# A change to a kernel

A Trainium2 kernel in Tile. Each change is traced through the code before it is run; then its result is given, and at the end why.

## The inputs

From the reference program:

~~~python
D_MODEL = 2048
BATCH = 1
SEQ = 256
DEPTH = 1
HEAD_DIM = 64
N_Q_HEADS = 16
N_KV_HEADS = 2
GQA_GROUP = N_Q_HEADS // N_KV_HEADS
ATTN_WIDTH = N_Q_HEADS * HEAD_DIM
KV_WIDTH = N_KV_HEADS * HEAD_DIM
WINDOW = 128
BLOCK = 128
MIX_WIDTH = D_MODEL
CONV_WIDTH = MIX_WIDTH - ATTN_WIDTH
CONV_GROUP_SIZE = 64
N_CONV_GROUPS = CONV_WIDTH // CONV_GROUP_SIZE
CONV_KERNEL = 31
IN_WIDTH = ATTN_WIDTH + 2 * KV_WIDTH + 2 * CONV_WIDTH
D_FF = 5632
LN_EPS = 1e-5
DEEPNORM_ALPHA = (2.0 * DEPTH) ** 0.25
DEEPNORM_BETA = (8.0 * DEPTH) ** -0.25
ATTN_SCALE = 1.0 / math.sqrt(HEAD_DIM)
kernel_name = "hymba_swa_sink_conformer_conv_macaron_deepnorm"
_drawn_inputs = setup_inputs
def setup_inputs(seed: int = 0) -> dict:
    key = jax.random.key(seed)
    ks = jax.random.split(key, 24)
    L = DEPTH
    nrm = lambda k, shape, s: jax.random.normal(k, shape, jnp.float32) * s
    gain = lambda k, n: 1.0 + nrm(k, (L, n), 0.02)
    return {
        "x": nrm(ks[0], (BATCH, SEQ, D_MODEL), 1.0),
        "ffn1_w_gate": nrm(ks[1], (L, D_MODEL, D_FF), D_MODEL ** -0.5),
        "ffn1_w_up": nrm(ks[2], (L, D_MODEL, D_FF), D_MODEL ** -0.5),
        "ffn1_w_down": nrm(ks[3], (L, D_FF, D_MODEL), D_FF ** -0.5 * DEEPNORM_BETA),
        "ln1_g": gain(ks[4], D_MODEL),
        "ln1_b": nrm(ks[5], (L, D_MODEL), 0.02),
        "w_in": nrm(ks[6], (L, D_MODEL, IN_WIDTH), D_MODEL ** -0.5),
        "b_in": nrm(ks[7], (L, IN_WIDTH), 0.02),
        "attn_sinks": nrm(ks[8], (L, N_Q_HEADS), 0.5),
        "conv_dw_w": nrm(ks[9], (L, CONV_KERNEL, CONV_WIDTH), CONV_KERNEL ** -0.5),
        "conv_dw_b": nrm(ks[10], (L, CONV_WIDTH), 0.02),
        "conv_ln_g": gain(ks[11], CONV_WIDTH),
        "conv_ln_b": nrm(ks[12], (L, CONV_WIDTH), 0.02),
        "w_out": nrm(ks[13], (L, MIX_WIDTH, D_MODEL), MIX_WIDTH ** -0.5 * DEEPNORM_BETA),
        "b_out": nrm(ks[14], (L, D_MODEL), 0.02),
        "ln2_g": gain(ks[15], D_MODEL),
        "ln2_b": nrm(ks[16], (L, D_MODEL), 0.02),
        "ffn2_w_gate": nrm(ks[17], (L, D_MODEL, D_FF), D_MODEL ** -0.5),
        "ffn2_w_up": nrm(ks[18], (L, D_MODEL, D_FF), D_MODEL ** -0.5),
        "ffn2_w_down": nrm(ks[19], (L, D_FF, D_MODEL), D_FF ** -0.5 * DEEPNORM_BETA),
        "ln3_g": gain(ks[20], D_MODEL),
        "ln3_b": nrm(ks[21], (L, D_MODEL), 0.02),
    }
def setup_inputs(seed=0):
    import zlib
    import numpy as np
    out = dict(_drawn_inputs(seed))
    spreads = {}
    factors = {'ln1_g': 2.81,
     'b_in': 6.866,
     'attn_sinks': 48.72,
     'conv_dw_b': 6.252,
     'conv_ln_g': 102.507,
     'conv_ln_b': 102.192,
     'b_out': 29.601,
     'ln2_g': 2.712,
     'ln2_b': 2.874,
     'ln3_g': 23.669,
     'ln3_b': 22.844,
     'ln1_b': 5.714}
    for name, (base, spread) in spreads.items():
        noise = np.random.default_rng([zlib.crc32(name.encode()), seed]).standard_normal(out[name].shape)
        drawn = base * np.exp(spread * noise) if base else spread * noise
        out[name] = __import__('jax').numpy.asarray(drawn.astype(out[name].dtype))
    for name, factor in factors.items():
        out[name] = (out[name] * factor).astype(out[name].dtype)
    return out
~~~

## The kernel

This version passes the check below. Parts that the changes do not touch are left out, as marked.

~~~python
import math
from contextlib import ExitStack
import concourse.bass as bass
import concourse.tile as tile
from concourse import mybir
from concourse._compat import with_exitstack
from concourse.masks import make_identity
F32 = mybir.dt.float32
F32R = mybir.dt.float32r
BF16 = mybir.dt.bfloat16
I32 = mybir.dt.int32
AF = mybir.ActivationFunctionType
ALU = mybir.AluOpType
AX = mybir.AxisListType
PSUM = bass.MemoryType.PSUM
P = 128
D = 2048
S = 256
DFF = 5632
KT = D // P
JT = DFF // P
JA = 24
JG = 2
NC_ = D // 512
HD = 64
NT = 8
CK = 31
ALPHA = 2.0 ** 0.25
SCALE = 1.0 / math.sqrt(HD)
EPS = 1e-5
NEG = -1e30
RSQRT_SEED = float(0x5F3759DF)
RAW_BUFS = 4
RING = 8
LEAD = 7
SKEW = 6
BEHIND = 7
LAST = 8
BC = 6
ORDER = "ccqqccqqccqqcc"
CAP = 1.6
FILL = 4.0
CONV_AT = (1, 3, 1)
HB = 5
TURNS = 4
WARM = 15
POOL_FIRST = (2, 3)
POOL_SPLITS = range(8, 76)
ZB = 5
LN_AT = (
# ... lines 51 to 53 left out
ATT = ((1, 1, 3, 3, 6, 8, 9), (1, 2, 4, 4, 6, 8, 9))
ENGINES = {getattr(mybir.EngineType, e) for e in ("PE", "DVE", "Activation", "Pool", "SP")}
class Steps:
    def __init__(self, nc, pool, sources, head, pooled, xT, x_raw, xcat):
        self.nc, self.pool, self.sources, self.head, self.pooled = nc, pool, sources, head, pooled
        self.xT, self.x_raw, self.xcat = xT, x_raw, xcat
        self.loaded = self.open = self.whole = self.done = self.used = self.now = 0
        self.jobs, self.ready = [], {}
        self.later, self.background, self.backlog = [], None, 0.0
        self.most = len(sources)
        n = KT // 2
        self.order = [g * n + t for t in range(TURNS) for g in range(2)]
        self.order += [g * n + t for g in range(2) for t in range(TURNS, n)]
    def get_x(self, k0, nk):
        k = slice(k0, k0 + nk)
        src = self.xT[k0 // 2].rearrange("p (k n) -> p k n", k=2)
        self.nc.sync.dma_start(self.x_raw[:, k], src)
        self.jobs.append((None, self.x_raw[:, k], self.xcat[:, k]))
    def get(self, raw, n, at, width):
        src = self.sources[n][:, at : at + width] if n >= 4 else self.head[n, at // 512]
        self.nc.sync.dma_start(raw[:, at : at + width], src)
        self.jobs.append((n, raw[:, at : at + width], at))
    def raw(self):
        n = self.loaded
        self.loaded += 1
        self.open += 1
        return self.pool.tile([P, 1024], F32, tag="raw", name=f"raw{n}", bufs=RAW_BUFS)
    def load(self):
        while self.open < RAW_BUFS and self.loaded < len(self.sources):
            n = self.loaded
            if n < 4:
                raws = [self.raw(), self.raw()]
                self.get_x(n, 2)
                for q in range(2):
                    for i in range(2):
                        self.get(raws[i], n + i, q * 512, 512)
                self.jobs += [("free", None, None)] * 2
                continue
            raw = self.raw()
            if n < len(self.order) and self.order[n] < KT // 2:
                self.get_x(2 * self.order[n], 2)
            self.get(raw, n, 0, 1024)
            self.jobs.append(("free", None, None))
    def split(self):
        nc = self.nc
        n, raw, at = self.jobs.pop(0)
        if n is None:
            nc.scalar.copy(at[:, :, 0, :], raw)
            nc.vector.tensor_tensor(out=at[:, :, 1, :], in0=raw, in1=at[:, :, 0, :].bitcast(F32), op=ALU.subtract)
        else:
            if n not in self.ready:
                self.ready[n] = [
                    self.pool.tile([P, 1024], F32R, tag=t, name=f"{t}{n}", bufs=RING) for t in ("hi", "lo")
                ]
            cols = slice(at, at + raw.shape[1])
            hi, lo = (t[:, cols] for t in self.ready[n])
            nc.scalar.copy(hi, raw)
            eng = nc.gpsimd if n in self.pooled else nc.vector
            eng.tensor_tensor(out=lo, in0=raw, in1=hi.bitcast(F32), op=ALU.subtract)
            if eng is nc.vector:
                self.vector(1.16, 1.3)
            if cols.stop == 1024:
                self.whole = n + 1
        while self.jobs and self.jobs[0][0] == "free":
            self.jobs.pop(0)
            self.open -= 1
            self.load()
    def ahead(self, most):
        while most > 0 and self.jobs:
            n = self.jobs[0][0]
            if n is not None and n >= min(self.used + LEAD, self.done + RING, self.most):
                break
            self.split()
            most -= 1
    def take(self):
        n = self.used
        self.used += 1
        while n >= self.whole:
            self.split()
        return self.ready.pop(n)
    def release(self):
        self.done += 1
    def until(self, n=None):
        self.most = len(self.sources) if n is None else self.used + n
    def at(self, delay, work, after=False):
        self.later.append((self.now + delay, after, work))
    def vector(self, us, ready=0.0):
        self.backlog = max(self.backlog, ready) + us
    def tensor(self, us):
        self.backlog = max(0.0, self.backlog - us)
    def tick(self, us):
        self.tensor(us)
        if self.background is not None:
            self.background()
    def step(self, us=2.6):
        self.now += 1
        self.tensor(us)
        for after in (False, True):
            due = [x for x in self.later if x[0] <= self.now and x[1] == after]
            self.later = [x for x in self.later if not (x[0] <= self.now and x[1] == after)]
            for x in due:
                x[2]()
            if not after:
                self.ahead(2)
        if self.background is not None:
            self.background()
@with_exitstack
# ... lines 161 to 163 left out
):
    nc = tc.nc
    const = ctx.enter_context(tc.tile_pool(name="const", bufs=1))
    small = ctx.enter_context(tc.tile_pool(name="small", bufs=4))
    wpool = ctx.enter_context(tc.tile_pool(name="wpool", bufs=1))
    act = ctx.enter_context(tc.tile_pool(name="act", bufs=1))
    psA = ctx.enter_context(tc.tile_pool(name="psA", bufs=2, space=PSUM))
    psB, psC = (ctx.enter_context(tc.tile_pool(name=n, bufs=2, space=PSUM)) for n in ("psB", "psC"))
    xcat = act.tile([P, KT, 2, S], F32R, tag="xcat", name="xcat0")
    sources = []
    def add_ffn(wu, wd):
        for j0, j1 in ((0, JA), (JA, JT)):
            for g in range(j0 // JG, j1 // JG):
                sources.extend(wu[g, q, h] for q in range(4) for h in range(2))
            for c in range(NC_):
                sources.extend(wd[c, g, h] for g in range(j0 // 4, j1 // 4) for h in range(2))
    add_ffn(wu1, wd1)
    first = len(sources)
    sources.extend(win[i, h] for i in range(26) for h in range(2))
    for half in (0, 1):
        for c in range(NC_):
            sources.extend(wout[c, 2 * half + g, h] for g in range(2) for h in range(2))
    second = len(sources)
    add_ffn(wu2, wd2)
    pooled = {first + i for i in POOL_SPLITS}
    for n in (first, second):
        pooled |= {n + i for i in POOL_FIRST}
    pooled.add(second + BEHIND - 1)
    xt = act.tile([P, 2, D], F32, tag="xt", name="xt")
    st = Steps(nc, wpool, sources, head, pooled, xT, xt.rearrange("p b (k n) -> p (b k) n", n=S), xcat)
    st.load()
    ones = act.tile([P, 1024], BF16, tag="z", name="ones", bufs=ZB)
    nc.vector.memset(ones[:, :256], 1.0)
    idle = psA.tile([P, 2, 512], F32, tag="gu", name="idle")
    for _ in range(WARM):
        nc.tensor.matmul(idle[:, 0, :256], ones[:, :P], ones[:, :256], start=True, stop=True)
    ident = const.tile([P, P], F32, name="ident")
    make_identity(nc, ident)
    mask = const.tile([P, 3 * P], BF16, name="mask")
    nc.gpsimd.memset(mask, 0.0)
    for lo_, base, mult, step in ((0, 0, 1, -1), (P, -1, -1, 1), (2 * P, 0, 1, -1)):
# ... lines 205 to 208 left out
    bias = const.tile([P, 26], F32, name="bias")
    cw_sb = const.tile([P, NT, CK], F32, name="cw_sb")
    cp_sb = const.tile([P, 3, NT], F32, name="cp_sb")
    psink = const.tile([P, NT, 2, 2], F32, name="psink")
    nsink = const.tile([P, NT, 2, 2], F32, name="nsink")
    def load_constants():
        nc.sync.dma_start(bias, b_in)
        nc.sync.dma_start(cw_sb, cw)
        nc.sync.dma_start(cp_sb, cpar)
        nc.sync.dma_start(
            psink, sinks.rearrange("t b h -> (t b h)").partition_broadcast(P).rearrange("p (t b h) -> p t b h", t=NT, b=2)
        )
        nc.gpsimd.tensor_scalar(out=nsink, in0=psink, scalar1=-1.0, scalar2=None, op0=ALU.mult)
        nc.gpsimd.tensor_scalar(out=bias[:, 18:], in0=bias[:, 18:], scalar1=0.5, scalar2=None, op0=ALU.mult)
        nc.gpsimd.tensor_scalar(out=cw_sb, in0=cw_sb, scalar1=0.5, scalar2=None, op0=ALU.mult)
    def load_tokens(b):
        nc.sync.dma_start(xt[:, b], x[b * P : (b + 1) * P, :])
        st.at(4, lambda: nc.scalar.mul(xt[:, b], xt[:, b], ALPHA))
    def row_chunk(r, c, name):
        t = act.tile([P, 512], F32, tag="bc", name=name, bufs=BC)
        nc.sync.dma_start(t, rows[r, c * 512 : (c + 1) * 512].partition_broadcast(P))
        return t
    waiting = []
    def settle():
        if waiting:
            waiting.pop(0)()
    def evacuate(ps, b, c, factor, stats, stay=False, at=0):
        width = ps.shape[1]
        x_ = xt[:, b, c * 512 + at : c * 512 + at + width]
        y = ps if stay else x_
        nc.vector.scalar_tensor_tensor(out=y, in0=ps, scalar=factor, in1=x_, op0=ALU.mult, op1=ALU.add)
        st.vector(0.66, 0.3)
        if stats is not None:
            settle()
            w = 512 * NC_ // stats[b].shape[1]
            for g in range(0, width, w):
                nc.vector.bn_stats(out=stats[b][:, (512 * c + at + g) // w, :], in_=y[:, g : g + w])
    def new_stats(name, parts=1):
        tiles = [small.tile([P, NC_ * (1 + b), 6], F32, tag=f"st{b}", name=f"{name}{b}", bufs=1) for b in range(2)]
        return [t[:, : NC_ * (parts if b else 1)] for b, t in enumerate(tiles)]
    def rsqrt(var, y, between=()):
        v = small.tile([P, 1], F32, tag="rs_v", name="rs_v")
        w = small.tile([P, 1], F32, tag="rs_w", name="rs_w")
        t = small.tile([P, 1], F32, tag="rs_t", name="rs_t")
# ... lines 253 to 263 left out
    def norm_to_features(b, stats, par, gcol, xc):
# ... lines 265 to 267 left out
        def turn(c):
            if c % 2 == 0:
                tps.append(psA.tile([P, 2, 4, P], F32, tag="gu", name=f"tp{b}_{c}"))
            tp = tps[c // 2][:, c % 2]
            for k in range(4):
                nc.tensor.transpose(tp[:, k], zs[c][:, k * P : (k + 1) * P], ident)
        def scale(c):
            tp = tps[c // 2][:, c % 2]
            k4, cols = slice(4 * c, 4 * c + 4), slice(b * P, (b + 1) * P)
            full = zs[c].rearrange("p (k n) -> p k n", k=4)
            for k in range(4):
                g, be = (lnp[:, gcol + n, 4 * c + k : 4 * c + k + 1] for n in range(2))
                nc.scalar.activation(full[:, k], tp[:, k], AF.Identity, scale=g, bias=be)
            nc.scalar.copy(xc[:, k4, 0, cols], full)
            waiting.append(lambda: nc.vector.tensor_tensor(
                out=xc[:, k4, 1, cols], in0=full, in1=xc[:, k4, 0, cols].bitcast(F32), op=ALU.subtract
            ))
        def centre(c):
            zs[c] = act.tile([P, 512], F32, tag="z", name=f"z{b}_{c}", bufs=ZB)
            nc.vector.scalar_tensor_tensor(
                out=zs[c], in0=xt[:, b, c * 512 : (c + 1) * 512], scalar=mv[:, 0:1],
                in1=rp.to_broadcast([P, 512]), op0=ALU.subtract, op1=ALU.mult,
            )
# ... lines 291 to 295 left out
        rp = (psB, psC)[b].tile([P, 512], F32, tag="acc", name=f"rp{b}")[:, 0:1]
        nc.vector.tensor_copy(rp, r)
        for at, plan in LN_AT[b].items():
            at += behind - SKEW if b == 1 and at >= SKEW else 0
            for late, names in enumerate(plan.split("|")):
                for name in names.split():
                    work = lambda part=parts[name[0]], c=int(name[1:] or 0): part(c)
                    work() if at == 0 else st.at(at, work, late == 1)
    def residuals(par, row, more, eng, start, every):
        def scale():
            for b in range(2):
                nc.vector.tensor_scalar(
                    out=par[:, b, 3:4], in0=par[:, b, 2:3], scalar1=ALPHA, scalar2=None, op0=ALU.mult
                )
                nc.vector.tensor_scalar(
                    out=par[:, b, 1:2], in0=par[:, b, 0:1], scalar1=par[:, b, 3:4], scalar2=-1.0,
                    op0=ALU.mult, op1=ALU.mult,
                )
# ... lines 314 to 316 left out
            def get(c=c, at=at):
                g, be = row_chunk(row, c, f"rg{row}_{c}"), row_chunk(row + 1, c, f"rb{row}_{c}")
                bo = row_chunk(more, c, f"ro{row}_{c}") if more is not None else None
                ys = [xt[:, b, c * 512 : (c + 1) * 512] for b in range(2)]
                work = [lambda: nc.scalar.mul(be, be, ALPHA)]
                if more is not None:
                    work.append(lambda: eng.tensor_tensor(out=be, in0=be, in1=bo, op=ALU.add))
                for b in range(2):
                    work.append(lambda b=b: nc.scalar.activation(
                        ys[b], ys[b], AF.Identity, scale=par[:, b, 3:4], bias=par[:, b, 1:2]
                    ))
                    work.append(lambda b=b: eng.tensor_tensor(out=ys[b], in0=ys[b], in1=g, op=ALU.mult))
                    work.append(lambda b=b: eng.tensor_tensor(out=ys[b], in0=ys[b], in1=be, op=ALU.add))
                for n, x_ in enumerate(work):
                    st.at(5 + n, x_, True)
            st.at(at, get, True)
    def norm_to_rows(b, stats, par, gb, store, kept):
        mv, r = par[:, b, 0:2], par[:, b, 2:3]
        ys = [xt[:, b, c * 512 : (c + 1) * 512] for c in range(NC_)]
        ins = [kept.get((b, c), [ys[c]]) for c in range(NC_)]
        nc.vector.bn_aggr(out=mv, in_=stats[b].rearrange("p c s -> p (c s)"))
        def parts(c):
            at = 0
            for y in ins[c]:
                yield y, slice(at, at + y.shape[1])
                at += y.shape[1]
        def scaled(c):
            for y, cols in parts(c):
                nc.vector.scalar_tensor_tensor(
                    out=y, in0=y, scalar=mv[:, 0:1], in1=gb[c][0][:, cols], op0=ALU.subtract, op1=ALU.mult
                )
        def last(c):
            for y, cols in parts(c):
                nc.vector.scalar_tensor_tensor(
                    out=ys[c][:, cols], in0=y, scalar=r, in1=gb[c][1][:, cols], op0=ALU.mult, op1=ALU.add
                )
            store(b, c, ys[c], nc.sync)
# ... lines 354 to 356 left out
        else:
            s = small.tile([P, 1], F32, tag="rs_v", name="rs_s")
            w = small.tile([P, 1], F32, tag="rs_w", name="rs_w")
            t = small.tile([P, 1], F32, tag="rs_t", name="rs_t")
            y = small.tile([P, 1], F32, tag="rs_y", name="rs_y")
# ... lines 362 to 374 left out
        else:
# ... lines 376 to 378 left out
            store(b, 0, ys[0], nc.scalar)
    def mm3(ps, s_hi, s_lo, m_hi, m_lo, start, stop):
        nc.tensor.matmul(ps, s_hi, m_hi, start=start, stop=False)
        nc.tensor.matmul(ps, s_hi, m_lo, start=False, stop=False)
        nc.tensor.matmul(ps, s_lo, m_hi, start=False, stop=stop)
    def token_mm(ps, lhs, k0, t, nk, b, w):
        for q in range(2):
            k = 2 * t + q
            at = (slice(None), k0 + k, slice(b * P, (b + 1) * P))
            n = slice(q * 512, (q + 1) * 512)
            mm3(ps, lhs[0][at], lhs[1][at], w[0][:, n], w[1][:, n], k == 0, k == nk - 1)
    def token_mm_part(ps, lhs, t, nk, b, w, low):
        for q in range(2):
            k = 2 * t + q
            at = (slice(None), k, slice(b * P, (b + 1) * P))
            n = slice(q * 512, (q + 1) * 512)
            if low:
                nc.tensor.matmul(ps, lhs[1][at], w[0][:, n], start=False, stop=k == nk - 1)
            else:
                nc.tensor.matmul(ps, lhs[0][at], w[0][:, n], start=k == 0, stop=False)
                nc.tensor.matmul(ps, lhs[0][at], w[1][:, n], start=False, stop=False)
    def token_group(xc, skew):
        lhs = (xc[:, :, 0, :], xc[:, :, 1, :])
        ps = [(psB, psC)[b].tile([P, 512], F32, tag="acc", name=f"grp{b}") for b in range(2)]
        held = []
# ... lines 404 to 424 left out
    def first_groups(xc, done):
        lhs = (xc[:, :, 0, :], xc[:, :, 1, :])
        both = [[p.tile([P, 512], F32, tag="acc", name=f"grp{b}") for b, p in enumerate((psB, psC))]]
        gu = psA.tile([P, 2, 512], F32, tag="gu", name="grp")
        both.append([gu[:, 0], gu[:, 1]])
        n = 0
        while n < len(st.order):
            if n < 2 * TURNS:
                w = [st.take(), st.take()]
                t = st.order[n]
                for q in range(2):
                    for g in range(2):
                        if n + q == 0:
                            begin(both[g], lhs, w[g])
                            continue
                        for b in range(2):
                            k = 2 * t + q
                            at = (slice(None), k, slice(b * P, (b + 1) * P))
                            cols = slice(q * 512, (q + 1) * 512)
                            mm3(both[g][b], lhs[0][at], lhs[1][at], w[g][0][:, cols], w[g][1][:, cols], False, False)
                    if q == 0:
                        st.tick(2.72)
                for g in range(2):
                    st.release()
                    st.step(1.36)
                n += 2
                continue
            g, t = divmod(st.order[n], KT // 2)
            w = st.take()
            for b in range(2):
                token_mm(both[g][b], lhs, 0, t, KT, b, w)
            st.release()
            st.step()
            if t == KT // 2 - 1:
                done(g, both[g])
            n += 1
    def begin(ps, lhs, w):
        for i, (x_, y) in enumerate(((0, 0), (1, 0), (0, 1))):
            for b in range(2):
                nc.tensor.matmul(
                    ps[b], lhs[x_][:, 0, b * P : (b + 1) * P], w[y][:, :512], start=i == 0, stop=False
                )
    def tokens_by_pairs(lhs, k0, nk, factor):
        half = nk // 2
        for c in range(NC_):
            sums = [psB.tile([P, 512], F32, tag="acc", name=f"acc{b}") for b in range(2)]
# ... lines 471 to 484 left out
    def tokens_by(lhs, k0, nk, factor, stats, finish, kept=None, lag=0):
        half = nk // 2
        order = [(c, t) for c in range(NC_) for t in range(half)]
        skew = 0 if finish is None else SKEW if kept is None else LAST
        held, sums, halves = [], {}, []
        for n, (c, t) in enumerate(order):
            if t == 0:
                sums[c] = [psB.tile([P, 512], F32, tag="acc", name="acc0")]
                if kept is not None and c in (1, 2):
                    gu = psA.tile([P, 2, 512], F32, tag="gu", name="acc1")
                    sums[c].append(gu[:, 0])
                    halves.append(gu[:, 1, :256])
                else:
                    sums[c].append(psC.tile([P, 512], F32, tag="acc", name="acc1"))
                if kept is not None and c > 0:
                    kept[1, c] = [sums[c][1]] if c < NC_ - 1 else halves
            w = st.take()
            token_mm(sums[c][0], lhs, k0, t, nk, 0, w)
            if t == half - 1:
                evacuate(sums[c][0], 0, c, factor, stats)
            held.append((c, t, w))
            behind = lag if n < half - 1 else 0 if n < len(order) - skew else len(order)
            while len(held) > behind:
                c1, t1, w1 = held.pop(0)
                token_mm(sums[c1][1], lhs, k0, t1, nk, 1, w1)
                st.release()
            if t == half - 1 and not held:
                evacuate(sums[c][1], 1, c, factor, stats, kept is not None and c > 0)
            if n == len(order) - 1 and skew:
                finish(0)
            st.step()
        for n, (c, t, w) in enumerate(held):
            if kept is not None and n == skew - 2:
                for h, ps in enumerate(halves):
                    for _, t, w in held[n:]:
                        for q in range(2):
                            k = 2 * t + q
                            at = (slice(None), k0 + k, slice(P, 2 * P))
                            m = slice(q * 512 + h * 256, q * 512 + (h + 1) * 256)
                            mm3(ps, lhs[0][at], lhs[1][at], w[0][:, m], w[1][:, m], k == nk - 4, k == nk - 1)
                    evacuate(ps, 1, c, factor, stats, True, h * 256)
                for _ in range(2):
                    st.release()
                finish(1)
                break
            ends = kept is not None and n == skew - 3
            token_mm(sums[c][1], lhs, k0, t, 2 * t + 2 if ends else nk, 1, w)
            if ends:
                evacuate(sums[c][1], 1, c, factor, None)
            st.release()
            if t == half - 1:
                evacuate(sums[c][1], 1, c, factor, stats, kept is not None and c > 0)
            if n == skew - 1:
                finish(1)
            st.step()
    def ffn(xc, tag, skew, begun, prepare, finish, kept=None):
        with tc.tile_pool(name=f"ffn{tag}", bufs=2) as pool:
            for part, (j0, j1) in enumerate(((0, JA), (JA, JT))):
                n = j1 - j0
                hh = pool.tile([P, JA, S], F32R, tag="hh", name=f"hh{part}", bufs=1)
                hl = pool.tile([P, JA, S], F32R, tag="hl", name=f"hl{part}", bufs=1)
                def group(j, ps, hh=hh, hl=hl):
                    ht = pool.tile([P, 2, JG * P], F32, tag="ht", name="ht")
                    hf = pool.tile([P, JG, S], F32, tag="hf", name="hf")
                    for b in range(2):
                        sl = pool.tile([P, JG * P], F32, tag="sl", name="sl")
                        nc.scalar.activation(sl, ps[b][:, : JG * P], AF.Silu)
                        nc.vector.tensor_tensor(out=ht[:, b], in0=sl, in1=ps[b][:, JG * P :], op=ALU.mult)
                    def turn(f):
                        for t in range(4):
                            src = ht[32 * t : 32 * t + 32].rearrange("p b (j f n) -> p f b j n", j=JG, n=32)
                            dst = hf[32 * f : 32 * f + 32].rearrange("p j (b t n) -> p t b j n", b=2, n=32)
                            nc.vector.transpose(dst[:, t], src[:, f])
                    def split():
                        js = slice(j, j + JG)
                        nc.scalar.copy(hh[:, js], hf)
                        nc.vector.tensor_tensor(out=hl[:, js], in0=hf, in1=hh[:, js].bitcast(F32), op=ALU.subtract)
                    for f in range(4):
                        st.at(1 + f, lambda f=f: turn(f), True)
                    st.at(5, split, True)
                j = 0
                if xc is xcat and part == 0:
                    first_groups(xc, lambda g, ps: group(g * JG, ps))
                    begun()
                    j = 2 * JG
                while j < n:
                    first = part == 0 and j == 0
                    group(j, token_group(xc, skew if first else 0))
                    if first:
                        begun()
                    j += JG
                if part == 1:
                    prepare(pool)
                stats = new_stats(f"st{tag}", 1 if kept is None else 2) if part == 1 else None
                tokens_by((hh, hl), 0, n, 0.5, stats, (lambda b: finish(b, stats)) if part == 1 else None,
                          kept if part == 1 else None)
    def params(name):
        return small.tile([P, 2, 4], F32, tag=name, name=name, bufs=1)
    lnp = const.tile([P, 4, KT], F32, name="lnp")
    const.tile([P, 40], F32, name="fill")
    def begun1():
        load_constants()
        nc.sync.dma_start(lnp, ln_cols)
        for b in range(2):
            st.at(8 + 4 * b, lambda b=b: load_tokens(b))
    x1 = act.tile([P, KT, 2, S], F32R, tag="xcat", name="xcat1")
    par1, par2, par3 = params("par1"), params("par2"), params("par3")
    ffn(xcat, "1", 0, begun1, lambda pool: None, lambda b, s: norm_to_features(b, s, par1, 0, x1))
    x2 = mixer(tc, nc, locals())
    rows3, kept = [], {}
    eps = small.tile([P, 1], F32, tag="eps", name="eps", bufs=1)
    nc.gpsimd.memset(eps, EPS)
    def prepare3(pool):
        nc.scalar.activation(small.tile([P, 1], F32, tag="rs_v", name="rs_s"), eps, AF.Sqrt)
        for c in range(NC_):
            g = pool.tile([P, 512], F32, tag="g3", name=f"g3{c}", bufs=NC_)
            nc.sync.dma_start(g, rows[5, c * 512 : (c + 1) * 512].partition_broadcast(P))
            rows3.append((g, row_chunk(6, c, f"b3{c}")))
    def store(b, c, y, queue):
        queue.dma_start(out[b * P : (b + 1) * P, c * 512 : (c + 1) * 512], y)
    ffn(
        x2, "2", BEHIND, lambda: residuals(par2, 3, None, nc.vector, 4, 6), prepare3,
        lambda b, s: norm_to_rows(b, s, par3, rows3, store, kept), kept,
    )
def mixer(tc, nc, env):
    act, small, st = env["act"], env["small"], env["st"]
    psA, psB, psC = env["psA"], env["psB"], env["psC"]
    xt, x1, mm3, tokens_by = env["xt"], env["x1"], env["mm3"], env["tokens_by"]
    bias, cw_sb, cp_sb, nsink, psink = (env[k] for k in ("bias", "cw_sb", "cp_sb", "nsink", "psink"))
    ident, mask = env["ident"], env["mask"]
    blk = [slice(b * P, (b + 1) * P) for b in range(2)]
    with tc.tile_pool(name="mix", bufs=1) as pool:
        mh = pool.tile([P, 2 * NT, S], F32R, name="mh")
        ml = pool.tile([P, 2 * NT, S], F32R, name="ml")
        cv = pool.tile([P, NT, S], F32, name="cv")
        bk = act.tile([P, 512], F32, tag="bc", name="bk", bufs=BC)
        nc.sync.dma_start(bk, env["b_tok"].partition_broadcast(P))
        grp = env["token_group"](x1, SKEW)
        kvq = pool.tile([P, 2, 512], F32, name="kvq")
        kT = pool.tile([P, S], F32, name="kT")
        qTs = {t: pool.tile([P, S], F32, tag="qT", name="qT", bufs=3) for t in range(2)}
# ... lines 626 to 628 left out
        def turn_first():
            tq = psA.tile([P, 2, 512], F32, tag="gu", name="tq")
# ... lines 631 to 659 left out
        def joined(ps, out, bias_col=None):
            part = pool.tile([P, S], F32, tag="sg", name="part", bufs=2)
            nc.scalar.copy(part, ps[:, S:])
            taps(FILL)
            if bias_col is None:
                nc.vector.tensor_tensor(out=out, in0=ps[:, :S], in1=part, op=ALU.add)
            else:
                nc.vector.scalar_tensor_tensor(
                    out=out, in0=ps[:, :S], scalar=bias_col, in1=part, op0=ALU.add, op1=ALU.add
                )
            st.vector(0.45, 0.9)
        hcs = [pool.tile([P, CK - 1 + S], F32, name=f"hc{i}") for i in range(HB)]
# ... lines 672 to 674 left out
        def start(lane, i, hc, taps_, ends):
            acc = psC.tile([P, 512], F32, tag="acc", name="conv")[:, :S]
            last = len(taps_) - 1 if ends else None
            lane.extend((k, n == 0, n == last, i, hc, acc) for n, k in enumerate(taps_))
            return acc
        def fill(lane, other):
            if todo:
                i, hc = todo.pop(0)
                starts.append(i)
                start(lane, i, hc, range(CK), True)
            elif len(starts) == NT and len(other) > 3:
                half = [x_[0] for x_ in other[:-1]][len(other) // 2 :]
                i, hc = other[0][3:5]
                other[:] = [x_ for x_ in other if x_[0] not in half]
                acc = start(lane, i, hc, half, False)
                starts.append(lambda: nc.vector.tensor_tensor(out=cv[:, i], in0=acc, in1=cv[:, i], op=ALU.add))
        def taps(cap=CAP):
            for lane, other in zip(lanes, lanes[::-1]):
                if not lane:
                    fill(lane, other)
            active = [lane for lane in lanes if lane]
            while active and st.backlog < cap:
                for lane in active:
                    tap(*lane.pop(0))
                st.vector((0.52, 0.82)[len(active) - 1])
                active = [lane for lane in active if lane]
            if not any(lanes) and len(starts) > NT:
                starts.pop()()
        def tap(k, first, last, i, hc, acc):
            out, x_, w = cv[:, i] if last else acc, hc[:, k : k + S], cw_sb[:, i, k : k + 1]
            if not first:
                nc.vector.scalar_tensor_tensor(out=out, in0=x_, scalar=w, in1=acc, op0=ALU.mult, op1=ALU.add)
            elif k == 0:
                nc.vector.tensor_scalar(
                    out=out, in0=x_, scalar1=w, scalar2=cp_sb[:, 0, i : i + 1], op0=ALU.mult, op1=ALU.add
                )
            else:
                nc.vector.tensor_scalar(out=out, in0=x_, scalar1=w, scalar2=None, op0=ALU.mult)
        def gate(i, ps):
            sg = pool.tile([P, S], F32, tag="sg", name="sg", bufs=2)
            joined(ps, ps[:, :S])
            nc.scalar.activation(sg, ps[:, :S], AF.Tanh, bias=bias[:, 18 + i : 19 + i], scale=0.5)
            return sg
        def glu(i, ps, sg):
            hc = hcs[i % HB]
            joined(ps, ps[:, :S], bias[:, 10 + i : 11 + i])
            nc.vector.scalar_tensor_tensor(
                out=hc[:, CK - 1 :], in0=sg, scalar=1.0, in1=ps[:, :S], op0=ALU.add, op1=ALU.mult
            )
            st.vector(0.42)
            todo.append((i, hc))
        spans = [slice(0, P), slice(P, 3 * P)]
        def attend(i):
            qT = qTs.pop(i)
            sc = psA.tile([P, 2, 512], F32, tag="gu", name="sc")
# ... lines 730 to 735 left out
            nm = small.tile([P, 2, 2], F32, tag="nm", name="nm")
            sm = small.tile([P, 2, 2], F32, tag="sm", name="sm")
            pr = pool.tile([P, 2, 3 * P], F32, tag="pr", name="pr", bufs=2)
            pT = pool.tile([P, 2, 3 * P], F32, tag="pT", name="pT", bufs=2)
# ... lines 740 to 756 left out
            def exps():
                for h in range(2):
                    for b in range(2):
                        nc.scalar.activation(
                            pr[:, h, spans[b]], sc[:, h, spans[b]], AF.Exp, bias=nm[:, b, h : h + 1], scale=SCALE,
                            accum_out=sm[:, b, h : h + 1],
                        )
                nc.scalar.activation(se, sk, AF.Exp)
            def shares():
                nc.vector.tensor_tensor(out=sm, in0=se, in1=sm, op=ALU.add)
                nc.vector.reciprocal(sm, sm)
                st.vector(0.4, 0.5)
            def divide():
                for h in range(2):
                    for b in range(2):
                        nc.scalar.mul(pr[:, h, spans[b]], pr[:, h, spans[b]], sm[:, b, h : h + 1])
            def turn():
                tp = psA.tile([P, 2, 512], F32, tag="gu", name="tp")
                for h in range(2):
                    for n in range(3):
                        nc.tensor.transpose(
                            tp[:, h, n * P : (n + 1) * P], pr[:, h, n * P : (n + 1) * P], ident
                        )
                nc.scalar.copy(pT, tp[:, :, : 3 * P])
                st.tensor(0.7)
                tps.append(tp)
            def values():
                o = tps[0][:, :, 3 * P :]
                st.tensor(0.9)
                rows = [slice(h * HD, (h + 1) * HD) for h in range(2)]
                for n, (ob, vb, start, stop) in enumerate(((0, 0, True, True), (1, 0, True, False), (1, 1, False, True))):
                    for h, r in enumerate(rows):
                        nc.tensor.matmul(o[r, ob], v[vb][:, r], pT[:, h, n * P : (n + 1) * P], start=start, stop=stop)
            def keep():
                o = tps[0][:, :, 3 * P :]
                m = [x_[:, i].rearrange("p (b n) -> p b n", b=2) for x_ in (mh, ml)]
                nc.scalar.copy(m[0], o)
                nc.vector.tensor_tensor(out=m[1], in0=o, in1=m[0].bitcast(F32), op=ALU.subtract)
                st.vector(0.4, 1.0)
# ... lines 796 to 799 left out
        st.background = taps
        nconv, nq = 0, 2
        for kind in ORDER:
            ps = psB.tile([P, 512], F32, tag="acc", name=f"in_{kind}")
            features(ps)
            if kind == "c":
                sg = gate(nconv, ps)
                st.step(1.13)
                ps = psB.tile([P, 512], F32, tag="acc", name="in_a")
# ... lines 809 to 811 left out
            else:
                qTs[nq] = pool.tile([P, S], F32, tag="qT", name="qT", bufs=3)
# ... lines 814 to 819 left out
        def channel_norm(b):
            tk = psA.tile([P, 2, 512], F32, tag="gu", name="tk")
            cst = small.tile([P, 2, 6], F32, tag="cst", name="cst")
            mv = small.tile([P, 2], F32, tag="mv", name=f"cmv{b}")
            r = small.tile([P, 1], F32, tag="cr", name=f"cr{b}")
# ... lines 825 to 828 left out
            def normed():
                for c in range(2):
                    nc.vector.bn_stats(out=cst[:, c], in_=tk[:, c])
                nc.vector.bn_aggr(out=mv, in_=cst.rearrange("p c s -> p (c s)"))
                env["rsqrt"](mv[:, 1:2], r)
                for c in range(2):
                    nc.vector.tensor_scalar(
                        out=cv[:, 4 * c : 4 * c + 4, blk[b]], in0=tk[:, c].rearrange("p (i n) -> p i n", i=4),
                        scalar1=mv[:, 0:1], scalar2=r, op0=ALU.subtract, op1=ALU.mult,
                    )
            def swish():
                zt = psA.tile([P, 2, 512], F32, tag="gu", name="zt")
                for i in range(NT):
                    nc.tensor.transpose(zt[:, i // 4, (i % 4) * P : (i % 4 + 1) * P], cv[:, i, blk[b]], ident)
                for c in range(2):
                    sw = act.tile([P, 4, P], F32, tag="z", name="sw", bufs=ZB)
# ... lines 845 to 855 left out
        def conv_end():
            if any(lanes) or todo:
                return taps()
            st.background = None
            channel_norm(0)
            st.at(CONV_AT[2], lambda: channel_norm(1))
        st.background = conv_end
# ... lines 863 to 867 left out
        stats = env["new_stats"]("stm")
        x2 = act.tile([P, KT, 2, S], F32R, tag="xcat", name="xcat2")
# ... lines 870 to 873 left out
def _layout(inputs):
    import numpy as np
    f = {k: np.asarray(v) for k, v in inputs.items()}
    x = f["x"][0]
    def cols(w, n):
        return halves(w.reshape(KT, P, n, P).transpose(2, 1, 0, 3).reshape(n, P, KT * P))
    def halves(w):
        return w.reshape(w.shape[:-1] + (2, 1024)).swapaxes(-2, -3)
    def rows_of(w):
        n = w.shape[0] // (4 * P)
        m = w.shape[1] // 512
        return w.reshape(n, 4, P, m, 512).transpose(3, 0, 2, 1, 4).reshape(m, n, P, 2048)
    def steps_of(w):
        return halves(rows_of(w))
    def up(g, u):
        both = [w.reshape(D, JT // JG, 1, JG * P) for w in (g, u)]
        return steps_of(np.concatenate(both, axis=2).reshape(D, 2 * DFF))
# ... lines 891 to 896 left out
    for kind in ORDER:
# ... lines 898 to 931 left out
def kernel(**inputs):
# ... lines 933 to 937 left out
    for name, a in _layout(inputs).items():
        a = np.ascontiguousarray(a)
        arrays[f"in_{name}"] = a
        args.append(nc.dram_tensor(f"in_{name}", a.shape, mybir.dt.from_np(a.dtype), kind="ExternalInput").ap())
    args.append(nc.dram_tensor("out_0", (S, D), F32, kind="ExternalOutput").ap())
# ... lines 943 to 948 left out
~~~

## The check

Each version is built for the chip and then run in the instruction-level simulator with its race detector on. The run must end, and the outputs must be finite and agree with the reference within bounds. A version can fail by a data race, a semaphore race, a deadlock, NaN or inf, wrong values, a read of memory that it has not written, or a refusal by the build. The simulator fills memory that was never written with NaN and refuses most reads of bytes that still belong to an earlier tile. Tile gives a tile its slot at its first write; tiles of one tag take their slots in the order in which the code first writes them, while other ready work may be reordered; a deadlock over slots is found when the kernel is built. The race detector takes semaphore waits and drains, with what follows from them, as order. Queue order serves between TensorE's matmuls and transposes, except in the row-tile case below; on another engine it does not order a compute instruction's write after an earlier compute instruction's read, whatever the distance. It also counts as data races, when nothing orders them, two engines on one PSUM bank and 32-partition quadrant, reads included; two matmuls from different row tiles of one tiling mode into one bank and quadrant; and two Pool instructions in which different Q7 cores both read or both write the same 16 partitions, the cores being counted from each operand's start partition. A wait on an engine's compute instruction covers its earlier compute instructions. Most reads of SBUF or PSUM bytes last written under another tensor's name are refused, padding included.

## Change 1, to the kernel above

~~~diff
--- before.py
+++ after.py
@@ -19,7 +19,9 @@
 DFF = 5632
 KT = D // P
 JT = DFF // P
-JA = 24
+PARTS = ((0, 16), (16, 32), (32, 44))
+KINDS = ("SSCSSCSC", "SSCSSCSC", None)
+BLOCKS = {"S": 7, "C": 4}
 JG = 2
 NC_ = D // 512
 HD = 64
@@ -57,7 +59,7 @@
     def __init__(self, nc, pool, sources, head, pooled, xT, x_raw, xcat):
         self.nc, self.pool, self.sources, self.head, self.pooled = nc, pool, sources, head, pooled
         self.xT, self.x_raw, self.xcat = xT, x_raw, xcat
-        self.loaded = self.open = self.whole = self.done = self.used = self.now = 0
+        self.loaded = self.open = self.opened = self.whole = self.done = self.used = self.now = 0
         self.jobs, self.ready = [], {}
         self.later, self.background, self.backlog = [], None, 0.0
         self.most = len(sources)
@@ -89,15 +91,62 @@
                         self.get(raws[i], n + i, q * 512, 512)
                 self.jobs += [("free", None, None)] * 2
                 continue
+            if isinstance(self.sources[n], tuple):
+                if self.opened == 2:
+                    return
+                self.load_set(n)
+                continue
             raw = self.raw()
             if n < len(self.order) and self.order[n] < KT // 2:
                 self.get_x(2 * self.order[n], 2)
             self.get(raw, n, 0, 1024)
             self.jobs.append(("free", None, None))
+    def load_set(self, n):
+        raws = [self.raw(), self.extra.tile([P, 1024], F32, tag="rawx", name=f"rawx{n}", bufs=2)]
+        self.opened += 1
+        self.loaded += 3
+        for raw, src in zip(raws, self.sources[n][0]):
+            self.nc.sync.dma_start(raw, src)
+        self.jobs += [(n + i, raws, work) for i, work in ((0, self.plain), (1, self.sums), (1, self.second), (2, self.third), (3, self.fourth))]
+    def pair(self, n):
+        self.ready[n] = [self.pool.tile([P, 1024], F32R, tag=t, name=f"{t}{n}", bufs=RING) for t in ("hi", "lo")]
+        return self.ready[n]
+    def parted(self, n, raw, eng, us):
+        hi, lo = (t[:, : raw.shape[1]] for t in self.pair(n))
+        self.nc.scalar.copy(hi, raw)
+        eng.tensor_tensor(out=lo, in0=raw, in1=hi.bitcast(F32), op=ALU.subtract)
+        if eng is self.nc.vector:
+            self.vector(us, 1.3)
+        self.whole = n + 1
+    def plain(self, n, raws):
+        self.parted(n, raws[0], self.nc.gpsimd, 0)
+    def sums(self, n, raws):
+        a, b = ([r[:, :512], r[:, 512:]] for r in raws)
+        t = self.extra.tile([P, 1024], F32, tag="sum", name=f"sum{n}", bufs=1)
+        self.sum = t
+        sub = self.nc.vector.tensor_tensor
+        sub(out=t[:, :512], in0=b[0], in1=a[0], op=ALU.subtract)
+        sub(out=b[0], in0=b[1], in1=b[0], op=ALU.subtract)
+        sub(out=t[:, 512:], in0=b[1], in1=t[:, :512], op=ALU.subtract)
+        self.vector(2.07, 0.3)
+    def second(self, n, raws):
+        self.parted(n, raws[1], self.nc.vector, 1.16)
+        self.opened -= 1
+    def third(self, n, raws):
+        self.parted(n, self.sum, self.nc.vector, 1.16)
+    def fourth(self, n, raws):
+        a = raws[0][:, 512:]
+        self.nc.vector.tensor_tensor(out=a, in0=a, in1=self.sum[:, 512:], op=ALU.subtract)
+        self.vector(0.69, 0.3)
+        self.parted(n, a, self.nc.gpsimd, 0)
+        self.open -= 1
     def split(self):
         nc = self.nc
         n, raw, at = self.jobs.pop(0)
-        if n is None:
+        if callable(at):
+            at(n, raw)
+            self.load()
+        elif n is None:
             nc.scalar.copy(at[:, :, 0, :], raw)
             nc.vector.tensor_tensor(out=at[:, :, 1, :], in0=raw, in1=at[:, :, 0, :].bitcast(F32), op=ALU.subtract)
         else:
@@ -172,11 +221,17 @@
     xcat = act.tile([P, KT, 2, S], F32R, tag="xcat", name="xcat0")
     sources = []
     def add_ffn(wu, wd):
-        for j0, j1 in ((0, JA), (JA, JT)):
+        for (j0, j1), kinds in zip(PARTS, KINDS):
             for g in range(j0 // JG, j1 // JG):
                 sources.extend(wu[g, q, h] for q in range(4) for h in range(2))
-            for c in range(NC_):
-                sources.extend(wd[c, g, h] for g in range(j0 // 4, j1 // 4) for h in range(2))
+            pairs = [divmod(t, 2) for t in range(j0 // 2, j1 // 2)]
+            if kinds is None:
+                sources.extend(wd[c, g, h] for c in range(NC_) for g, h in pairs)
+                continue
+            for c in range(0, NC_, 2):
+                for kind, (g, h) in zip(kinds, pairs):
+                    both = (wd[c, g, h], wd[c + 1, g, h])
+                    sources.extend(both if kind == "C" else [(both, i) for i in range(4)])
     add_ffn(wu1, wd1)
     first = len(sources)
     sources.extend(win[i, h] for i in range(26) for h in range(2))
@@ -537,15 +592,93 @@
             if n == skew - 1:
                 finish(1)
             st.step()
+    def by_sums(hh, hl, kinds, factor):
+        firsts = [sum(BLOCKS[k] for k in kinds[:t]) for t in range(len(kinds))]
+        final = kinds.rindex("S")
+        for c in range(0, NC_, 2):
+            one, seven = (p.tile([P, 512], F32, tag="acc", name="sum") for p in (psB, psC))
+            mid = psA.tile([P, 2, 512], F32, tag="gu", name="sum")
+            two, four = (p.tile([P, 512], F32, tag="acc", name="sum") for p in (psB, psC))
+            end = psA.tile([P, 2, 512], F32, tag="gu", name="sum")
+            bank = {1: one, 7: seven, 5: mid[:, 0], 6: mid[:, 1], 2: two, 4: four, 3: end[:, 0], 0: end[:, 1]}
+            uses = {k: kinds.count("S") for k in (1, 5, 6, 7)}
+            uses |= {k: kinds.count("S") + 2 * kinds.count("C") for k in (2, 3, 4)} | {0: 2 * kinds.count("C")}
+            left = dict(uses)
+            ys = {(i, j): xt[:, 1 - i, (c + j) * 512 : (c + j + 1) * 512] for i in range(2) for j in range(2)}
+            tmp = {}
+            def product(k, block, w, half):
+                cols = slice(half * 512, (half + 1) * 512)
+                left[k] -= 1
+                mm3(
+                    bank[k], hh[:, block], hl[:, block], w[0][:, cols], w[1][:, cols],
+                    left[k] == uses[k] - 1, left[k] == 0,
+                )
+            def add(out, k, other):
+                nc.vector.scalar_tensor_tensor(
+                    out=out, in0=bank[k], scalar=factor, in1=other, op0=ALU.mult, op1=ALU.add
+                )
+                st.vector(0.66, 0.3)
+            def shared():
+                tmp.update((k, act.tile([P, 512], F32, tag="z", name="part", bufs=ZB)) for k in range(4))
+                nc.scalar.mul(tmp[0], bank[1], factor)
+                add(tmp[1], 6, tmp[0])
+                add(tmp[2], 7, tmp[1])
+                add(tmp[3], 5, tmp[1])
+                add(ys[1, 1], 5, ys[1, 1])
+                for at, k in (((0, 0), 0), ((0, 1), 3), ((1, 0), 2), ((1, 1), 2)):
+                    nc.gpsimd.tensor_tensor(out=ys[at], in0=ys[at], in1=tmp[k], op=ALU.add)
+            for t, kind in enumerate(kinds):
+                a = firsts[t]
+                ends = t == len(kinds) - 1
+                if kind == "S":
+                    u0 = st.take()
+                    product(1, a, u0, 0)
+                    st.ahead(1)
+                    u1 = st.take()
+                    product(7, a + 5, u1, 0)
+                    st.ahead(1)
+                    u2 = st.take()
+                    product(5, a + 3, u2, 0)
+                    product(6, a + 4, u2, 1)
+                    st.step(2.7)
+                    product(2, a + 2, u0, 1)
+                    st.release()
+                    st.release()
+                    st.ahead(1)
+                    product(3, a + 6, u1, 1)
+                    st.release()
+                    u3 = st.take()
+                    product(4, a + 1, u3, 0)
+                    st.release()
+                    if t == final:
+                        shared()
+                    st.step(2.0)
+                else:
+                    for i, (p, q) in enumerate(((2, 4), (3, 0))):
+                        w = st.take()
+                        for k, blocks in ((p, (1, 3)), (q, (0, 2))):
+                            for half in range(2):
+                                product(k, a + blocks[half], w, half)
+                        st.release()
+                        if ends:
+                            for k, at in ((p, (0, i)), (q, (1, i))):
+                                add(ys[at], k, ys[at])
+                        st.step()
+                if ends and kind == "S":
+                    for k, at in ((2, (0, 0)), (4, (1, 0)), (3, (0, 1)), (0, (1, 1))):
+                        if uses[k]:
+                            add(ys[at], k, ys[at])
     def ffn(xc, tag, skew, begun, prepare, finish, kept=None):
         with tc.tile_pool(name=f"ffn{tag}", bufs=2) as pool:
-            for part, (j0, j1) in enumerate(((0, JA), (JA, JT))):
+            st.extra = pool
+            for part, ((j0, j1), kinds) in enumerate(zip(PARTS, KINDS)):
                 n = j1 - j0
-                hh = pool.tile([P, JA, S], F32R, tag="hh", name=f"hh{part}", bufs=1)
-                hl = pool.tile([P, JA, S], F32R, tag="hl", name=f"hl{part}", bufs=1)
-                def group(j, ps, hh=hh, hl=hl):
-                    ht = pool.tile([P, 2, JG * P], F32, tag="ht", name="ht")
-                    hf = pool.tile([P, JG, S], F32, tag="hf", name="hf")
+                ends = part == len(PARTS) - 1
+                blocks = 2 * n if kinds is None else sum(BLOCKS[k] for k in kinds)
+                hh, hl = (pool.tile([P, blocks, P], F32R, tag=t, name=f"{t}{part}", bufs=1) for t in ("hh", "hl"))
+                def group(j, ps, hh=hh, hl=hl, kinds=kinds):
+                    ht = pool.tile([P, 2, JG * P], F32, tag="ht", name="ht", bufs=1)
+                    hf = pool.tile([P, JG, S], F32, tag="hf", name="hf", bufs=1)
                     for b in range(2):
                         sl = pool.tile([P, JG * P], F32, tag="sl", name="sl")
                         nc.scalar.activation(sl, ps[b][:, : JG * P], AF.Silu)
@@ -555,10 +688,24 @@
                             src = ht[32 * t : 32 * t + 32].rearrange("p b (j f n) -> p f b j n", j=JG, n=32)
                             dst = hf[32 * f : 32 * f + 32].rearrange("p j (b t n) -> p t b j n", b=2, n=32)
                             nc.vector.transpose(dst[:, t], src[:, f])
+                    h4 = hf.rearrange("p j (b n) -> p (j b) n", n=P)
+                    s4 = ht.rearrange("p b (j n) -> p (b j) n", n=P)
+                    t = j // JG
+                    a = 2 * j if kinds is None else sum(BLOCKS[k] for k in kinds[:t])
+                    def parted(at, src, eng):
+                        hi, lo = (x_[:, at : at + src.shape[1]] for x_ in (hh, hl))
+                        nc.scalar.copy(hi, src)
+                        eng.tensor_tensor(out=lo, in0=src, in1=hi.bitcast(F32), op=ALU.subtract)
                     def split():
-                        js = slice(j, j + JG)
-                        nc.scalar.copy(hh[:, js], hf)
-                        nc.vector.tensor_tensor(out=hl[:, js], in0=hf, in1=hh[:, js].bitcast(F32), op=ALU.subtract)
+                        if kinds is None or kinds[t] == "C":
+                            return parted(a, h4, nc.vector)
+                        for o, x_, y, op in (
+                            (0, h4[:, 0], h4[:, 2], ALU.add), (2, h4[:, 1], h4[:, 0], ALU.subtract),
+                            (1, s4[:, 0], h4[:, 1], ALU.subtract), (3, h4[:, 3], s4[:, 1], ALU.subtract),
+                        ):
+                            nc.vector.tensor_tensor(out=s4[:, o], in0=x_, in1=y, op=op)
+                        parted(a, h4[:, 1:], nc.gpsimd)
+                        parted(a + 3, s4, nc.gpsimd)
                     for f in range(4):
                         st.at(1 + f, lambda f=f: turn(f), True)
                     st.at(5, split, True)
@@ -573,11 +720,13 @@
                     if first:
                         begun()
                     j += JG
-                if part == 1:
-                    prepare(pool)
-                stats = new_stats(f"st{tag}", 1 if kept is None else 2) if part == 1 else None
-                tokens_by((hh, hl), 0, n, 0.5, stats, (lambda b: finish(b, stats)) if part == 1 else None,
-                          kept if part == 1 else None)
+                if kinds is not None:
+                    by_sums(hh, hl, kinds, 0.5)
+                    continue
+                prepare(pool)
+                stats = new_stats(f"st{tag}", 1 if kept is None else 2)
+                lhs = [x_.rearrange("p (j b) n -> p j (b n)", b=2) for x_ in (hh, hl)]
+                tokens_by(lhs, 0, n, 0.5, stats, lambda b: finish(b, stats), kept)
     def params(name):
         return small.tile([P, 2, 4], F32, tag=name, name=name, bufs=1)
     lnp = const.tile([P, 4, KT], F32, name="lnp")
@@ -597,7 +746,7 @@
     def prepare3(pool):
         nc.scalar.activation(small.tile([P, 1], F32, tag="rs_v", name="rs_s"), eps, AF.Sqrt)
         for c in range(NC_):
-            g = pool.tile([P, 512], F32, tag="g3", name=f"g3{c}", bufs=NC_)
+            g = act.tile([P, 512], F32, tag="z", name=f"g3{c}", bufs=ZB)
             nc.sync.dma_start(g, rows[5, c * 512 : (c + 1) * 512].partition_broadcast(P))
             rows3.append((g, row_chunk(6, c, f"b3{c}")))
     def store(b, c, y, queue):
~~~

### Trace

1. The diff, hunk by hunk.
 - Constants: `JA` goes; `PARTS`, `KINDS`, `BLOCKS` come (3 parts of 16, 16, 12 tiles).
 - `Steps.__init__`: `opened`.
 - `load`/`load_set`/`pair`/`parted`/`plain`/`sums`/`second`/`third`/`fourth`: tags `raw`, `rawx` (2 slots), `sum` (1), `hi`/`lo` (8).
 - `split`: callable jobs.
 - `add_ffn`: the weight order.
 - `by_sums`: PSUM tags `acc` (psB, psC), `gu`; SBUF tag `z`; `xt`.
 - `ffn`: `hh`/`hl` as `[P, blocks, P]`; `ht`, `hf` with one buffer; sums of activations; `tokens_by` only for the last part.
 - `prepare3`: `g3` moves to `act` tag `z`.

2. Source counts. Part 0: 8 groups × 8 = 64 up sources. pairs = t 0..7, matching 8 kinds. Per c pair: S gives 4 entries, C gives 2; 5·4+3·2 = 26; two c pairs give 52. In `by_sums`, S takes u0..u3 (4) and C takes 2. Counts agree. Part 2: 48 up, 4·6 = 24 down; `tokens_by` with nk=12 has half=6, 24 takes. pairs for part 2: t 16..21, g 8..10. The old order used j0//4..j1//4 = 8..11; same.

3. The algebra. With A activations: blocks h4[(j b)]: h0=(j0,b0), h1=(j0,b1), h2=(j1,b0), h3=(j1,b1). In a Winograd layout, M = rows b, K = j (two k tiles per source), N = c pair. Weight raw a = wd[c] with halves a[0] (k0), a[1] (k1); b = wd[c+1], likewise. So the B matrix is B11=a0, B12=b0, B21=a1, B22=b1.
 `sums`: t1 = b0−a0 (=B12−B11); b[0] := b1−b0 (B22−B12); t2 = b1−t1 = B22−B12+B11. In Winograd: T1 = B12−B11, T2 = B22−T1, T3 = B22−B12, T4 = T2−B21. `fourth`: a1 := a1−t2 = −T4.
 u0 = plain: (a0, a1) = (B11, B21). u1 = second: (T3, B22). u2 = (T1, T2). u3 = −T4.

4. Activation sums, group S. s4 = ht viewed as 4 blocks, overwritten: s4[0] = h0+h2?, s4[2] = h1−h0, s4[1] = s4[0]−h1, s4[3] = h3−s4[1]. Take ops with "A" having the rows' roles swapped: let A11'=h1 (row b=1,k0), A12'=h3, A21'=h0, A22'=h2. Winograd: S1 = A21+A22 = h0+h2; S2 = S1−A11 = s4[1]; S3 = A11−A21 = h1−h0 = s4[2]; S4 = A12−S2 = s4[3]. This is consistent with `ys[(i,j)]` using xt[:, 1−i].
 Block layout: h4[:,1:] to a..a+2: a=h1=A11, a+1=h2=A22, a+2=h3=A12. s4 to a+3..a+6: S1, S2, S3, S4.
 Products: P1 = A11·B11: product(1,a,u0,0) ok. P7 = S3·T3: (7,a+5,u1 half 0) ok. P5 = S1·T1: (5,a+3,u2,0) ok. P6 = S2·T2: ok. P2 = A12·B21: (2,a+2,u0,1) ok. P3 = S4·B22: (3,a+6,u1,1) ok. P4 = A22·(−T4): (4,a+1,u3,0): C21 = U − A22·T4, so plus ok.
 Final: U1 = P1+P6; U2 = U1+P7; U3 = U1+P5; C11 = P1+P2; C12 = U3+P3; C21 = U2−P4' (+bank 4); C22 = U2+P5. `shared`: tmp0 = P1, tmp1 = U1, tmp2 = U2, tmp3 = U3. ys(1,1) += P5, then += tmp2. ys(0,0)+=tmp0; (0,1)+=tmp3; (1,0)+=tmp2. Correct. Factor: add(tmp1,6,tmp0) scales bank by 0.5 and adds tmp; consistent.

5. C kinds: blocks a..a+3 = h0,h1,h2,h3. For i=0, w = wd[c]; bank p=2 gets blocks (1,3) times halves 0,1: row b=1, column c: C11. Bank 4 gets (0,2): row b=0, C21. i=1: w=wd[c+1], bank 3: C12; bank 0: (1,1). Consistent. `parted(a, h4, ...)` writes 4 blocks; BLOCKS C=4.

6. Use counts: nS=5, nC=3: banks 2,3,4: 5+6=11, bank 0: 6. Actual: bank 2 once per S, twice per C; ok. Start flag when left==uses−1, so the first; in a bank of its own. last mm3 stop. The last kind is "C" (SSCSSCSC): final = 6; ends at t=7 adds p then q for each i, after bank completion. For i=0, bank 2 and 4 finish with left 0 at the last C's w=0. ok. ys(1,1) for bank 0 on i=1. All drained.

7. PSUM allocation: does each pool have two slots per tag? psB: `one`, `two`; psC: `seven`, `four`; psA: `mid`, `end` 2×2 banks. Total 2+2+4 = 8 banks. First-write order: tiles of one tag in code order: `one` before `two` yes; `mid` before `end`: product 5 writes mid in u2, then 3 writes end; first kind S. `seven` before `four` yes. Next c: `one` needs a previous slot freed: old `one` released after `shared` in t=6. The slot's earlier occupant for `two` in the second round is the first round's `two`. Fine: `one` gets a freed slot while final adds run. Part end → next `token_group` takes psB/psC acc. Fine.

8. GpSimd operands: `nc.gpsimd.tensor_tensor(out=ys[at], in0=ys[at], in1=tmp[k])` is SBUF only. `parted` on gpsimd uses SBUF. `nc.scalar.mul(tmp[0], bank[1], factor)` reads PSUM; legal. VectorE `add`: one PSUM input. ok. `sub` all SBUF. F32R outputs on Pool: the original already had eng=gpsimd writing F32R lo.

9. Tag `z`: 5 slots of 512 F32; `shared` takes 4 per round, their first writes: tmp0 (ACT), tmp1, tmp2, tmp3 in order. tmp0, tmp2 and tmp3 are freed by Pool adds, tmp1 by the VectorE adds. Earlier users: `ones` is `[P,1024]` BF16, 2 KiB. ok. `prepare3` takes four `z` slots for g3, held until norm_to_rows' end. Then does any other `z` user follow in ffn2? `residuals` uses `bc`. `centre` belongs to norm_to_features, for ffn1 and the mixer only; ffn2 finishes with norm_to_rows, whose printed lines show none. The previous z tiles (by_sums tmp, part 1) are released. Five slots, four live: fits. DMA writes of g3 wait the releases.

10. `bc` tag: 6 slots. row_chunk(6,c) 4 live; as before. But `residuals` in ffn2: `begun` runs after the first group in part 0; delays: start 4, every 6, 4 chunks: work through step about 4+18+5+7=34 steps. Part 0 now has 8 groups rather than 12; steps per group about 8 at most, so 7·8=56 steps remain before `by_sums`. The lambdas are due at 34 and so end before by_sums adds to xt. With the step count in token_group left out (partly), 8 sources each released with a step matches the printed first_groups pattern. For ffn1, `load_tokens` at 8, 12, then mul +4: begun1 after first_groups (2 groups); 6 groups × 8 = 48 steps left. Closed for the printed count.

11. Late `split` of the last group. `group(j)` for j=14 schedules turn at steps 1..4, split at 5 (after=True). In by_sums, does the first product using those blocks come after step 5? Last group is kind t=7 (C), used after S S C S S C S: steps 2·5+2·2=14 > 5 steps. Group 6 (S, j=12) was 8 steps earlier. Fine. For ffn1 part 0 with first_groups the last groups are ordinary. In part 2, last group j=10: blocks used at tokens_by t=5; steps before it 5 (one per n, n=0..4) — each n ends with st.step(): after n=4, now+5, the split is run in step 5 (after). Then n=5 reads. In the old code the last part also used group at t=half−1=9. Now n=5 reads after exactly 5 steps. `x[0] <= self.now`: delay 5 with now+5: due. The step after the group's own call: group is called after token_group returns; its steps done before. So fine with 0 lag. Closed by `self.now += 1` five times.

12. hh of the next part: tag hh with bufs=1: part 1's hh is first written in split of its group 0, needing release of part 0's hh: last reads are in by_sums before. Program order good. Sizes: blocks = 5·7+3·4=47 → 47·128·4 = 24064 B; part 2: 24·512 = 12288. Earlier 24·256·4=24576. OK.

13. ht, hf bufs=1: group j's tiles: ht is [P,2,256] F32 = 2048 B; first written by DVE mult at group; previous group's hf/ht released after previous split (5 steps later; groups are 8 steps apart). In first_groups for ffn1: done(0) at g=0 t=7, then g=1's remaining TURNS..n = 4 steps, then done(1). Order: n from 2·TURNS=8: g=0 t=4..7 then g=1 t=4..7. group(0) is called at g0,t7 after its st.step(). Then g1 t4..t7: 4 steps, then group(2): 4 steps passed, only turns 1..4 issued. Split of group 0 is due at the 5th step. So group(2)'s writes of ht come first in program order before group 0's split reads ht/hf. With bufs=1, is that a deadlock?

14. Follow it. group(2)'s `nc.vector.tensor_tensor(out=ht[:, b], ...)` is the first write of the second ht; it needs the slot whose holder, ht of group 0, is still to be accessed by split of group 0: `s4 = ht.rearrange(...)`, kinds[0]=="S", so s4 writes and reads on ht. That split is traced later on the DVE. Does Tile stall program order? Slot requests are per tag in order; other ready work may be reordered: split 0's DVE instructions depend on turn only, and may be scheduled ahead of the stalled mult. Then is it a deadlock? The scheduler holds a priority heap: the tensor_tensor waits for the release; split 0's instructions follow with lower priority and are ready when hh is allocated. hh: a first write, no earlier holder. `other ready work may be reordered`, so scheduling can proceed. Release of ht0 depends on all accessors, including the late ones. So a reorder resolves it unless split 0 depends on the blocked mult. It reads h4 = hf0, ht0. hf1's first write is turn of group 2, after step 1, blocked behind ht1. No dependence of split 0 on group 2. No cycle by data, so reordering resolves it.

15. Other single-slot tags: `sum`: jobs order sums, second, third, fourth per set; next set's sums later. Fine. `sl` bufs=2: sl first write (ACT), read by the mult; group(2)'s sl ok. PSUM: group(2)'s mult reads gu from first_groups, released after it; not blocking split 0.

16. Load limits. `open` < RAW_BUFS=4; load_set opens via `raw()` open+1; closed in `fourth`. `opened` incremented, decremented in `second` (rawx's last read is there; `sums` read it before). fine. But `fourth` reads raws[0], the sum. After `second`, a third rawx may open: rawx n's slot released. `split` calls load after each callable; `opened` returning means later loads retry. load called after fourth too. Ends with no stall: `return` at opened==2 always later retried by `second`. Then `loaded += 1` in `raw()` plus 3: 4 entries. ok. Names: raw{n}, fine.

17. Jobs after callables: the loop strips "free". `jobs` order n: n, n+1(sums), n+1.. `ahead` break test uses n. `take`: `while n >= self.whole: split()`. RING bound: ready.pop(n); release in order? In S: u0,u2 released after product 2; ring slot in code order. RING counts `done+RING`; taken ahead at most 3. `st.ahead(1)` before u1: limit min(used+7, done+8): ok. But two releases occur after product(2), while u1 (slot 2) is still read by product(3) next; released count 2 before u1's last read. An ahead(1) between runs at most one job; u1's slot is released by product(3), which comes afterwards in program; product(3) is TensorE work not dependent on it. Limit used+LEAD: used = u0+3, so n < u0+10; u0 and u2 have had their last reads, so two slots come free without u1's. With that one split issued before product 3(u1) in code: product(3) reads u1, ready. No dependence cycle.

18. `lo` on pooled sets: `plain` and `fourth` use Pool; the fourth's half tile of 512 columns: product uses half 0 only. Never reads the rest. `pooled` indices `second + BEHIND − 1` = 6 and 2,3 are up sources; fine.

19. `st.extra = pool` set in ffn, but loads for set sources happen inside load when `loaded` reaches 64+. ffn1: set after ffn entry; sets begin at n=64. At the boundary to ffn2: sources for ffn2 sets lie 64 after `second`; loaded leads by about 4+8. Fine. After ffn1, extra stale, unused before ffn2. Part 2 tail has no sets.

20. Space. ffn pool: dropped: ht, hf second copies (−4 KiB), hh/hl −1 KiB together, g3 −8 KiB (ffn2). Added: rawx 2×4 = 8 KiB, sum 4 KiB: 12 KiB. ffn2: −13+12 = −1 KiB. ffn1 had no g3: −5+12 = +7 KiB, but its pool was 8 KiB smaller than ffn2's, so it ends within ffn2's old size. Fits.

21. Race checks: Pool instructions all start at partition 0, so cores match. `shared` bank use: ACT mul on bank 1 with DVE on others: other banks. mid[:,0] read twice by DVE; PE has finished that bank. Tile orders per bank. `ys[1,1]` DVE then Pool: tracked dependencies. rounding: (F32R bitcast) f32 sums keep precision; Winograd's error small against fp32 bounds.

22. `lhs` in the last part: `x_.rearrange("p (j b) n -> p j (b n)", b=2)`, contiguous, so legal; indexing [:, k, b·P..] as list lhs[0][at]. Blocks order (j b): parted(a=2j, h4). ok. In tokens_by with SKEW/LAST=8, kept: half=6 now: skew 8 > half. order 24; `behind = lag if n < 5 else 0 if n < 24−8=16 else len(order)`. So held begins at n=16: c=2,t=4. Held n=16..23: (2,4),(2,5),(3,0)..(3,5). At n=17 t=5: evacuate sums[2][0]; held nonempty so sums[2][1] is left. At tail: n=0:(2,4), n=1:(2,5) → t==half−1 → evacuates c=2. Then (3,0)...n=5 is (3,3): skew−3 → ends: token_mm nk = 2·3+2=8, stop; evacuate(...,1,3,factor,None). Then n=6: halves, k==nk−4=8 start. Good. In the old code half=10, held all c=3. For SKEW=6: held (3,0..5) all. ok.

23. PSUM in that tail: sums[3][0] = psB, second slot; sums[3][1] psC; sums[2][1] = gu slot held (kept) with c=1 gu also: both gu slots kept, psC for c=0 and 3. The c=3 psB tile is written from n=18 while sums[2][1] still open: separate banks. Held ring: 8 unreleased takes from n=16 to 23: RING=8, hi/lo slots 8: n=23 take needs 8 live, exactly RING, same as the old LAST. n=16's predecessor n=15 was released. Order evacuations for stats: kept stats index by c; bn_stats before finish(1). The c=2 evacuate now comes after finish(0) in code: norm_to_rows(0) touches b=0 only; evacuate calls `settle`, harmless. `kept[1,2]` list: fixed. `evacuate(..., stay=True)` reads xt[1], writes PSUM. fine. finish(0)'s partly unseen lines may schedule through st.at; not guessed.

24. ffn1 finish: norm_to_features takes `z` tiles and `rp` psB/psC and `gu`. SKEW tail: held 6, as before. `rp` for b=0 in psB: before c=3's? Unchanged. `z`: five slots, `ones` and tmp long released.

25. Weighing. No closed-loop or wrong index stands. The riskiest access is group(2)'s write of the single `ht` slot traced before group 0's split; it closes because that split depends on nothing of group 2, if the scheduler picks ready work past it. hf1's first write is queued behind similarly. Yet all on DVE: the blocked mult sits in DVE's order only once its slot is granted. A residual deadlock risk lies there, and in space. Forecast: the version passes.

Verdict before the run: it passes the check (chance of passing: 66 in 100).

### Result

The version deadlocked.

~~~text
DeadlockException: Deadlock detected!
Tile ht_531 (needed by I-535, InstTensorTensor from kernel.py::685) is waiting for a slot of tag 'ht' (without tag= or offset=, a tile's tag is its name) of pool 'ffn1' (bufs=1); all of that tag's slots are held by ht_429.
Tile raw27_565 (needed by I-566, InstDMACopy from kernel.py::76) is waiting for a slot of tag 'raw' of pool 'wpool' (bufs=4); all of that tag's slots are held by raw23_459, raw24_481, raw25_503, raw26_525.
If the tiles on a line above must be live at the same time, raise bufs= for their tag or give some of them another tag.
  line 1092, in kernel: with tile.TileContext(nc) as tc:
~~~

## Trying a fix

Step 13 found this fault: ht_531 is group(2)'s tile, needed by I-535, and ht_429 is group 0's, whose `split` is traced later. Change 1's `bufs=1` on `ht` sets it off; raw27_565 is the jam behind it. The repair supplies a second `ht` slot.

~~~diff
--- before.py
+++ after.py
@@ -678,5 +678,5 @@
                 hh, hl = (pool.tile([P, blocks, P], F32R, tag=t, name=f"{t}{part}", bufs=1) for t in ("hh", "hl"))
                 def group(j, ps, hh=hh, hl=hl, kinds=kinds):
-                    ht = pool.tile([P, 2, JG * P], F32, tag="ht", name="ht", bufs=1)
+                    ht = pool.tile([P, 2, JG * P], F32, tag="ht", name="ht")
                     hf = pool.tile([P, JG, S], F32, tag="hf", name="hf", bufs=1)
                     for b in range(2):
~~~

The pool's default of two slots lets group(2) write before group 0's `split`; the third `ht` comes eight steps later. `hf` may keep one slot, because `split` of group 0 runs before group 2's first `turn` in the same step. The pool grows by 2048 bytes to 68608, below the 69208 of the mixer's printed tiles, so space should hold. A fault hidden in the sums or left-out lines remains possible. Chance of passing: 77 in 100.

The patched version passed the check.

The run confirms that a second `ht` slot ends the deadlock and that the pools still fit; it was not run on a chip. The `raw` wait ended with the same patch, so it came with the `ht` wait; the message names raw23_459 to raw26_525 as the holders but not what kept them from being released. "eight steps later" rests on the left-out loop of `token_group`. The patch cures the fault for the check and gives up only the 2048 bytes that the single slot saved; `hf` keeps its one slot.

## Why change 1 failed

The rule comes from the check's text and the message: a slot must be released before the next tile takes it. In this kernel everything is traced under `tc.manual_schedule(engines=ENGINES)`, so each engine keeps its written order, and group 0's `split` cannot pass the blocked mult on VectorE. The kernel before the change had two `ht` slots, and its `split` did not touch `ht`. The change takes a slot away and, through `s4`, also moves the holder's last access from the turns to the split.

On a chip. The build stops while the instructions are being ordered, so no program exists and nothing reaches a chip.

The trace in hindsight. Step 13 had the exact order: four steps, then `group(2)` ahead of split 0. Step 14 dismissed it with "So a reorder resolves it unless split 0 depends on the blocked mult." That took a permission, "other ready work may be reordered", for a guarantee, and looked only for a data dependence. Step 25 repeated the condition "if the scheduler picks ready work past it" and still forecast a pass. Its remark that "the blocked mult sits in DVE's order only once its slot is granted" rested on nothing printed.

The printed code sufficed to see the risk: `bufs=1`, delay 5 against four steps, and both the blocked mult and the split's sums on `nc.vector`. Step 15 looked at `sl` and PSUM but never asked what else might wait behind that mult on VectorE, such as the weight subtractions that have to run before `raw` slots are freed.

The rest of the step counts stand: later groups are at least eight steps apart, if `token_group`, whose loop is left out, steps once for each of its 8 up sources, so only the first pair has this gap of four. In the patched version two slots cover that gap.

To carry over. When a tag loses buffers and a holder's last access is queued by step delay, count the steps to the first write that takes the holder's slot again in every caller, the shortest gap included. If that write is traced first, do not count on the scheduler to move the release ahead of it.
